# A change to a kernel

A Trainium2 kernel in Tile. Each change is traced through the code before it is run; then its result is given, and at the end why.

## The reference

~~~python
import jax, jax.numpy as jnp
from jax import lax
import numpy as np
D_MODEL = 1024
BATCH = 1
SEQ = 1024
DEPTH = 1
CONV_CH = D_MODEL
CONV_WIDTH = 31
N_HEADS = 16
HEAD_DIM = 64
ATTN_DIM = N_HEADS * HEAD_DIM
DILATION_GROUPS = ((128, 1), (512, 4), (2048, 16))
ATTN_BLOCK = 128
D_FF = 2816
FFN_CONV_WIDTH = 3
EPS = 1e-6
SPLITS = (2 * CONV_CH, 2 * CONV_CH + ATTN_DIM, 2 * CONV_CH + 2 * ATTN_DIM, 2 * CONV_CH + 3 * ATTN_DIM)
IN_COLS = 2 * CONV_CH + 3 * ATTN_DIM + 2 * D_MODEL
kernel_name = "hybrid_conformer_conv_dilated_attn_block"
def rms_norm(x, g):
    xf = x.astype(jnp.float32)
    xf = xf * lax.rsqrt(jnp.mean(xf * xf, axis=-1, keepdims=True) + EPS)
    return (xf * g.astype(jnp.float32)).astype(x.dtype)
def causal_depthwise_conv(u, w, b):
    width, ch = w.shape
    out = lax.conv_general_dilated(
        u, w[:, None, :].astype(u.dtype), window_strides=(1,), padding=[(width - 1, 0)],
        dimension_numbers=('NWC', 'WIO', 'NWC'), feature_group_count=ch)
    return out + b.astype(u.dtype)
def alibi_slopes(n_heads):
    return 2.0 ** (-8.0 * jnp.arange(1, n_heads + 1, dtype=jnp.float32) / n_heads)
def dilated_window_attention(q, k, v, slopes, window, dilation):
    B, S, H, Dh = q.shape
    n_back = window // dilation
    L = S // dilation
    nb = -(-L // ATTN_BLOCK)
    Lp = nb * ATTN_BLOCK
    def to_sub(t):
        t = t.reshape(B, L, dilation, H, Dh).transpose(0, 2, 1, 3, 4).reshape(B * dilation, L, H, Dh)
        t = jnp.pad(t, ((0, 0), (0, Lp - L), (0, 0), (0, 0)))
        return t.reshape(B * dilation, nb, ATTN_BLOCK, H, Dh)
    def with_prev(t):
        prev = jnp.pad(t, ((0, 0), (1, 0), (0, 0), (0, 0), (0, 0)))[:, :-1]
        return jnp.concatenate([prev, t], axis=2)
    qb = to_sub(q)
    kc = with_prev(to_sub(k))
    vc = with_prev(to_sub(v))
    scores = jnp.einsum('nbqhd,nbkhd->nbhqk', qb, kc)
    steps = (jnp.arange(ATTN_BLOCK)[:, None] + ATTN_BLOCK) - jnp.arange(2 * ATTN_BLOCK)[None, :]
    valid = (steps >= 0) & (steps <= n_back)
    first_block = (jnp.arange(nb) == 0)[:, None, None]
    prev_cols = (jnp.arange(2 * ATTN_BLOCK) < ATTN_BLOCK)[None, None, :]
    valid = valid[None] & ~(first_block & prev_cols)
    dist = (steps * dilation).astype(jnp.float32)
    scores = scores - slopes[:, None, None] * dist
    scores = jnp.where(valid[None, :, None], scores, -jnp.inf)
    m = jnp.max(scores, axis=-1, keepdims=True)
    p = jnp.exp(scores - m)
    den = jnp.sum(p, axis=-1)
    o = jnp.einsum('nbhqk,nbkhd->nbqhd', p, vc) / jnp.swapaxes(den, 2, 3)[..., None]
    lse = jnp.swapaxes(m[..., 0] + jnp.log(den), 2, 3)
    def from_sub(t):
        rest = t.shape[3:]
        t = t.reshape(B, dilation, Lp, *rest)[:, :, :L]
        return jnp.swapaxes(t, 1, 2).reshape(B, S, *rest)
    return from_sub(o), from_sub(lse)
def setup_inputs(seed: int = 0) -> dict:
    key = jax.random.key(seed)
    ks = jax.random.split(key, 18)
    f32 = jnp.float32
    def nrm(k, shape, scale):
        return jax.random.normal(k, shape, f32) * scale
    return {
        'x': nrm(ks[0], (BATCH, SEQ, D_MODEL), 1.0),
        'norm1_g': 1.0 + nrm(ks[1], (DEPTH, D_MODEL), 0.1),
        'w_in': nrm(ks[2], (DEPTH, D_MODEL, IN_COLS), D_MODEL ** -0.5),
        'gate_b': nrm(ks[3], (DEPTH, 2 * D_MODEL), 0.02),
        'conv_w': nrm(ks[4], (DEPTH, CONV_WIDTH, CONV_CH), CONV_WIDTH ** -0.5),
        'conv_b': nrm(ks[5], (DEPTH, CONV_CH), 0.02),
        'conv_norm_g': 1.0 + nrm(ks[6], (DEPTH, CONV_CH), 0.1),
        'w_conv_out': nrm(ks[7], (DEPTH, CONV_CH, D_MODEL), CONV_CH ** -0.5),
        'q_norm_g': 1.0 + nrm(ks[8], (DEPTH, HEAD_DIM), 0.1),
        'k_norm_g': 1.0 + nrm(ks[9], (DEPTH, HEAD_DIM), 0.1),
        'w_attn_out': nrm(ks[10], (DEPTH, ATTN_DIM, D_MODEL), ATTN_DIM ** -0.5),
        'w_out': nrm(ks[11], (DEPTH, D_MODEL, D_MODEL), D_MODEL ** -0.5),
        'norm2_g': 1.0 + nrm(ks[12], (DEPTH, D_MODEL), 0.1),
        'w_up': nrm(ks[13], (DEPTH, D_MODEL, 2 * D_FF), D_MODEL ** -0.5),
        'ffn_conv_w': nrm(ks[14], (DEPTH, FFN_CONV_WIDTH, 2 * D_FF), FFN_CONV_WIDTH ** -0.5),
        'ffn_conv_b': nrm(ks[15], (DEPTH, 2 * D_FF), 0.02),
        'w_down': nrm(ks[16], (DEPTH, D_FF, D_MODEL), D_FF ** -0.5),
    }
def reference(x, norm1_g, w_in, gate_b, conv_w, conv_b, conv_norm_g, w_conv_out,
              q_norm_g, k_norm_g, w_attn_out, w_out, norm2_g, w_up, ffn_conv_w,
              ffn_conv_b, w_down):
    B, S, _ = x.shape
    slopes = alibi_slopes(N_HEADS)
    for l in range(DEPTH):
        h = rms_norm(x, norm1_g[l])
        z = h @ w_in[l].astype(h.dtype)
        glu_in, q, k, v, gate_logits = jnp.split(z, SPLITS, axis=-1)
        a_val, a_gate = jnp.split(glu_in, 2, axis=-1)
        a = a_val * jax.nn.sigmoid(a_gate)
        a = causal_depthwise_conv(a, conv_w[l], conv_b[l])
        a = jax.nn.silu(rms_norm(a, conv_norm_g[l]))
        y_a = a @ w_conv_out[l].astype(a.dtype)
        q = rms_norm(q.reshape(B, S, N_HEADS, HEAD_DIM), q_norm_g[l]).astype(jnp.float32) * HEAD_DIM ** -0.5
        k = rms_norm(k.reshape(B, S, N_HEADS, HEAD_DIM), k_norm_g[l]).astype(jnp.float32)
        v = v.reshape(B, S, N_HEADS, HEAD_DIM).astype(jnp.float32)
        outs, lses = [], []
        for window, dilation in DILATION_GROUPS:
            o_g, lse_g = dilated_window_attention(q, k, v, slopes, window, dilation)
            outs.append(o_g)
            lses.append(lse_g)
        mix = jax.nn.softmax(jnp.stack(lses), axis=0)
        o = jnp.einsum('gbsh,gbshd->bshd', mix, jnp.stack(outs))
        o = o.astype(x.dtype).reshape(B, S, ATTN_DIM)
        y_b = o @ w_attn_out[l].astype(o.dtype)
        g = jax.nn.sigmoid(gate_logits + gate_b[l].astype(gate_logits.dtype))
        g_a, g_b = jnp.split(g, 2, axis=-1)
        x = x + (g_a * y_a + g_b * y_b) @ w_out[l].astype(x.dtype)
        h = rms_norm(x, norm2_g[l])
        u = causal_depthwise_conv(h @ w_up[l].astype(h.dtype), ffn_conv_w[l], ffn_conv_b[l])
        u_val, u_gate = jnp.split(u, 2, axis=-1)
        x = x + (jax.nn.silu(u_gate) * u_val) @ w_down[l].astype(x.dtype)
    return x
_drawn_inputs = setup_inputs
def setup_inputs(seed=0):
    import zlib
    import numpy as np
    out = dict(_drawn_inputs(seed))
    spreads = {}
    factors = {'gate_b': 8.0, 'conv_b': 4.126, 'q_norm_g': 4.121, 'k_norm_g': 3.58, 'ffn_conv_b': 4.043}
    for name, (base, spread) in spreads.items():
        noise = np.random.default_rng([zlib.crc32(name.encode()), seed]).standard_normal(out[name].shape)
        drawn = base * np.exp(spread * noise) if base else spread * noise
        out[name] = __import__('jax').numpy.asarray(drawn.astype(out[name].dtype))
    for name, factor in factors.items():
        out[name] = (out[name] * factor).astype(out[name].dtype)
    return out
~~~

## The kernel

This version passes the check below. Parts that the changes do not touch are left out, as marked.

~~~python
import itertools
from collections import deque
from contextlib import ExitStack
import numpy as np
import concourse.bass as bass
import concourse.bacc as bacc
import concourse.tile as tile
from concourse import mybir
from concourse.bass_utils import run_bass_kernel_spmd
from concourse.masks import make_identity
from concourse._compat import with_exitstack
F32 = mybir.dt.float32
F32R = mybir.dt.float32r
AF = mybir.ActivationFunctionType
ALU = mybir.AluOpType
AX = mybir.AxisListType
PSUM = bass.MemoryType.PSUM
DRAM = bass.MemoryType.DRAM
P = 128
D = 1024
T = 1024
KT = D // P
H = 16
DH = 64
DFF = 2816
FT = DFF // P
CW = 31
FW = 3
EPS = 1e-6
LAG = 2
WARM = 7
FRONT = (0, 1, 0, 0, 0, 0, 1, 1)
BEHIND = (0, 1, 0, 2, 2, 0, 1, 1)
BACK = 12
READ = 5
DEEP = 2
NEAR_END = 4
VALUES = 6
COPIES = (-1, 0, 1)
APART = (2, 3, 4, 5, 6)
# ... lines 41 to 47 stand in the diff
C_CB = C_CW + KT * CW
C_CG = C_CB + KT
C_GB = C_CG + KT
C_FW = C_GB + 2 * KT
C_FB = C_FW + 2 * FT * FW
C_QG = C_FB + 2 * FT
C_KG = C_QG + 1
C_N = C_KG + 1
@with_exitstack
def block_kernel(ctx: ExitStack, tc: tile.TileContext, x, xT, x0, g2, pack, mask,
                 w_first, w_ch, w_qkv, w_co, w_ao, w_o, w_up, w_down, out):
    nc = tc.nc
    act, dve, pool, pe, sp = nc.scalar, nc.vector, nc.gpsimd, nc.tensor, nc.sync
    cst = ctx.enter_context(tc.tile_pool(name="cst", bufs=1))
    wp = ctx.enter_context(tc.tile_pool(name="wp", bufs=1))
    psB = ctx.enter_context(tc.tile_pool(name="psB", bufs=4, space=PSUM))
    pairs_cm = tc.tile_pool(name="psA", bufs=2, space=PSUM)
    psA = [pairs_cm.__enter__()]
    dr = ctx.enter_context(tc.tile_pool(name="dr", bufs=1, space=DRAM))
    def big_ps(name):
        return psA[0].tile([P, T], F32, tag="A", name=name)
    def bank_ps(name):
        return psB.tile([P, 512], F32, tag="B", name=name)
    pk = cst.tile([P, C_N], F32, name="pk")
    ident = cst.tile([P, P], F32, name="ident")
    ones = cst.tile([P, P], F32, name="ones")
    mhalf = cst.tile([P, 8], F32, name="mhalf")
    few = cst.tile([P, 8], F32, name="few")
    qkg, warm = few[:, 0:1], few[:, 1:8]
    def split(hi, lo, src):
        act.activation(hi, src, AF.Copy)
        dve.tensor_tensor(out=lo, in0=src, in1=hi.bitcast(F32), op=ALU.subtract)
    def stage(src, name):
        raw = wp.tile([P, 1024], F32, tag="raw", bufs=4, name=f"raw_{name}")
        sp.dma_start(raw.rearrange("p (a b) -> p a b", a=src.shape[1]) if len(src.shape) == 3 else raw, src)
        return raw
    def wsplit(src, name):
        hi = wp.tile([P, 1024], F32R, tag="whi", bufs=4, name=f"hi_{name}")[:, : src.shape[1]]
        lo = wp.tile([P, 1024], F32R, tag="wlo", bufs=4, name=f"lo_{name}")[:, : src.shape[1]]
        split(hi, lo, src)
        return hi, lo
    def wpiece(src, name, raw=None):
        raw = stage(src, name) if raw is None else raw
# ... lines 91 to 107 left out
        for half in range(2):
# ... lines 109 to 111 left out
        half, c0 = tt // 4, (tt % 4) * P
# ... lines 113 to 131 left out
    dq, dk = ([dr.tile([P, 2, 4, T], F32R, name=f"{n}{i}") for i in range(2)] for n in ("dq", "dk"))
    dv = [dr.tile([T, 8, P], F32R, name=f"dv{i}") for i in range(2)]
    db12 = [dr.tile([P, 4, 512], F32R, name=f"db12_{i}") for i in range(2)]
    dgate = [dr.tile([P, T], F32, name=f"dgate{i}") for i in range(16)]
    da = dr.tile([P, KT, T], F32, name="da")
    dya = [dr.tile([P, T], F32, name=f"dya{i}") for i in range(8)]
    do_ = dr.tile([KT, 2, P, T], F32, name="do")
    dff = [dr.tile([P, T], F32, name=f"dff{i}") for i in range(FT)]
# ... lines 140 to 144 left out
    count = [0, 0, 0]
    marks = [0, 0]
    def ask_piece(hi, lo, src):
        pieces.append((hi, lo, src, count[2]))
        count[0] += 1
    half_done, highs = [], []
    def piece_low():
        while half_done:
            hi, lo, src = half_done.pop(0)
            dve.tensor_tensor(out=lo, in0=src, in1=hi.bitcast(F32), op=ALU.subtract)
            count[1] += 1
    def piece_high(age=0):
        if pieces and count[2] - pieces[0][3] >= age:
            hi, lo, src, _ = pieces.popleft()
            highs.append(act.activation(hi, src, AF.Copy))
            half_done.append((hi, lo, src))
# ... lines 161 to 164 left out
    def side_steps(hT, da, firsts, seconds):
# ... lines 166 to 174 left out
        def ask_conv(half, k):
# ... lines 176 to 178 left out
            marks[half] = count[0]
        def gate(c, half):
            def go(w):
# ... lines 182 to 189 left out
                for _ in range(KT - 1):
                    yield next(steps)
                next(steps)
# ... lines 193 to 196 left out
            uses.append((w_ch[16 + c], f"gt{c}", go))
        def conv_out(c, half):
            def go(w):
# ... lines 200 to 203 left out
                for _ in range(KT - 1):
                    yield next(steps)
                next(steps)
# ... lines 207 to 210 left out
            uses.append((w_co[c], f"co{c}", go))
        for half in (1, 0):
            for c in firsts:
                gate(c, half)
        for half in range(2):
# ... lines 216 to 226 left out
        for i, (_, n, go) in enumerate(uses):
            while len(got) < min(len(keys), keys.index(n) + 3):
# ... lines 229 to 232 left out
                got[keys[k]] = w, count[0]
# ... lines 234 to 236 left out
            while count[1] < need:
                one_piece()
            yield from go(w)
    def load_split(dst, src, half, name, ks=range(0, KT, 2)):
# ... lines 241 to 254 left out
    p1_cm = tc.tile_pool(name="ph1", bufs=1)
    p1 = p1_cm.__enter__()
    if True:
        def room(n, a):
            t = pT.tile([P, 2048], F32, tag=f"{n}{a}", name=f"room_{n}{a}")
            return [t[:, 0:1024], t[:, 1024:2048]]
        rooms = [t for n, a in (("t1", 0), ("t1", 1), ("t2", 0), ("t2", 1)) for t in room(n, a)]
        rooms4 = room("t4", 1)
        g1c = p1.tile([P, KT], F32, name="g1c")
        bias2 = p1.tile([P, KT], F32, name="bias2")
        xt_ = [[rooms4[i - 2] if i > 1 and not half else
                p1.tile([P, CW - 1 + T], F32, tag="apad", bufs=9, name=f"xT{half}_{i}") for i in range(4)]
               for half in range(2)]
        xts = [[t[:, 0 if i or half else KT :][:, 0:T].rearrange("p (a b) -> p a b", a=2) for i, t in enumerate(ts)]
# ... lines 269 to 271 left out
        of_piece = lambda ts, k: ts[k // 2][:, k % 2 * 512 : k % 2 * 512 + 512]
        raw0 = [wp.tile([P, 1024], F32, tag="raw", bufs=4, name=f"raw_gv{n}") for n in range(4)]
        def first_weights(k):
            for i, c in enumerate(sides(k)):
                sp.dma_start(of_piece(raw0, k)[:, c],
                             w_first[k].rearrange("p c -> (p c)").rearrange("(i p c) -> i p c", i=len(sides(k)), p=P)[i])
        for k in range(KT):
            if k:
                sp.dma_start(xk(0, k), xT[0, k])
            else:
                sp.dma_start(xt_[0][0][:, 0 : KT + 512], x0)
            first_weights(k)
        xn = [None] * 8
        def natural(tt):
            xn[tt] = rooms[tt - 2] if tt > 1 else p1.tile([P, CW - 1 + T], F32, tag="apad", bufs=9, name=f"xn_{tt}")[:, 0:T]
            return sp.dma_start(xn[tt], x[tt * P : (tt + 1) * P, :])
        for tt in range(4, 8):
            natural(tt)
        for i in range(4):
            sp.dma_start(xts[1][i], xT[1, 2 * i : 2 * i + 2].rearrange("k p t -> p k t"))
        for tt in range(2):
            natural(tt)
        pool.memset(ones, 1.0)
        make_identity(nc, ident)
        pool.memset(mhalf, -0.5)
        pool.tensor_copy(g1c, xt_[0][0][:, 0:KT])
        hT = hb_tiles(hb1, "hT")
        st1 = p1.tile([P, 2, 8], F32, name="st1")
        fr = p1.tile([P, 8], F32R, name="fr")
        ones_r = p1.tile([P, P], F32R, name="ones_r")
        def squares(tt):
            act.activation(xn[tt], xn[tt], AF.Square, accum_out=st1[:, 0, tt : tt + 1])
        def factors(half):
            c = slice(half * 4, half * 4 + 4)
            rstd_of(st1[:, 1, c], st1[:, 0, c], D, st1[:, 0, c])
        def spread(half):
            ps = bank_ps(f"psr_{half}")
            for i, dg in enumerate(dgs[half]):
                pe.matmul(ps, ones_r, dg, start=(i == 0), stop=(i == 1))
            return ps
# ... lines 312 to 318 stand in the diff
                                  in1=f.unsqueeze(2).to_broadcast([P, 4, P]), op=ALU.mult)
            dve.tensor_scalar(fr[:, c], st1[:, 1, c], 1.0, None, op0=ALU.mult)
            diagonal(dgs[half][0], fr[:, c].bitcast(F32))
            dve.tensor_tensor(out=st1[:, 1, c], in0=st1[:, 1, c], in1=fr[:, c].bitcast(F32), op=ALU.subtract)
            diagonal(dgs[half][1], st1[:, 1, c])
        rows = [None, None]
        def high(half, k, scale=None):
            kw = {} if scale is None else {"scale": scale}
            act.activation(hT[0][half][:, k, :], xk(half, k), AF.Copy, **kw)
        def raw_high(k):
            if k:
                high(0, k, g1c[:, k : k + 1])
            else:
                dve.tensor_scalar(hT[0][0][:, 0, :], xk(0, 0), xt_[0][0][:, 0:1], 1.0, op0=ALU.mult, op1=ALU.mult)
        def raw_low(k):
            dve.scalar_tensor_tensor(out=hT[1][0][:, k, :], in0=xk(0, k), scalar=g1c[:, k : k + 1],
                                     in1=hT[0][0][:, k, :].bitcast(F32), op0=ALU.mult, op1=ALU.subtract)
        def normed(half, k):
            dve.scalar_tensor_tensor(out=xk(half, k), in0=xk(half, k), scalar=g1c[:, k : k + 1],
                                     in1=rows[half], op0=ALU.mult, op1=ALU.mult)
        def low(half, k):
            return dve.tensor_tensor(out=hT[1][half][:, k, :], in0=xk(half, k), in1=hT[0][half][:, k, :].bitcast(F32),
                              op=ALU.subtract)
        wfirst = [[wp.tile([P, 1024], F32R, tag=t, bufs=4, name=f"{t}_gv{n}") for n in range(4)] for t in ("whi", "wlo")]
        def first_split(k):
            raw, hi, lo = (of_piece(t, k) for t in (raw0, *wfirst))
            for c in sides(k):
                act.activation(hi[:, c], raw[:, c], AF.Copy)
                dve.tensor_tensor(out=lo[:, c], in0=raw[:, c], in1=hi[:, c].bitcast(F32), op=ALU.subtract)
        glu0 = {}
        def pair(c, half, ks, passes, which):
            o = glu0[c, half][which]
            at = slice((2 * c + which) * P, (2 * c + which + 1) * P)
            for k in ks:
                for wa, ha in passes:
                    pe.matmul(o, of_piece(wfirst[wa], k)[:, at], hT[ha][half][:, k, :],
# ... lines 355 to 362 stand in the diff
            if half == 0:
                padded(c)
            a = apad[c][:, :, 15 + half * 256 : 15 + half * 256 + 256]
            g, v = glu0.pop((c, half))
            sg = rooms[6 + half][:, c * 512 : c * 512 + 512]
            if raw:
                dve.tensor_tensor(out=sg, in0=g, in1=rows[half], op=ALU.mult)
                act.activation(sg, sg, AF.Sigmoid)
                dve.tensor_tensor(out=a, in0=turns(v), in1=turns(rows[half]), op=ALU.mult)
                dve.tensor_tensor(out=a, in0=a, in1=turns(sg), op=ALU.mult)
            else:
                act.activation(sg, g, AF.Sigmoid)
                dve.tensor_tensor(out=a, in0=turns(v), in1=turns(sg), op=ALU.mult)
        def banks(c, half, big):
            if big:
                t = big_ps(f"glu_{c}_{half}")
                glu0[c, half] = t[:, 0:512], t[:, 512:1024]
            else:
                glu0[c, half] = [bank_ps(f"glu{n}_{c}_{half}") for n in "gv"]
        ENG = mybir.EngineType
        HH, HL, LH = ((0, 0),), ((0, 1),), ((1, 0),)
        a, b = range(4), range(4, 8)
        with tc.manual_schedule(engines={ENG.Activation, ENG.DVE, ENG.PE}):
            early = bank_ps("early")
            for _ in range(WARM):
                pe.matmul(early[:, 0:P], ones, ones, start=True, stop=True)
            act.activation(bias2, ones[:, 0:KT], AF.Copy)
            act.activation(ones_r, ones, AF.Copy)
            for k in range(KT):
                raw_high(k)
                raw_low(k)
                first_split(k)
            for c in range(2):
                banks(c, 0, True)
            for tt in range(4, 8):
                squares(tt)
            factors(1)
            diagonals(1)
            for k in range(KT):
# ... lines 402 to 427 left out
            pair(1, 1, a, HH + HL + LH, 0)
            spread0 = spread(0)
            rows[0] = p1.tile([P, T], F32, tag="sqacc", bufs=1, name="rb")[:, 0:512]
            act.activation(rows[0], spread0, AF.Copy)
            pair(1, 1, b, HH + HL + LH, 0)
            glu0[1, 1].append(bank_ps("gluv_1_1"))
            pair(1, 1, range(8), HH + HL + LH, 1)
            for c in range(2):
                gated(c, 0, True)
            gated(0, 1, False)
            normed(0, 0)
            for k in range(KT):
                high(0, k)
                if k < 7:
                    normed(0, k + 1)
                settled1 = low(0, k)
                if k == 0:
                    w2 = [wpiece(w_ch[10], "g2", raw2[0])]
                elif k == 2:
                    w2.append(wpiece(w_ch[2], "v2", raw2[1]))
                elif k == 4:
                    gated(1, 1, False)
        behind_norm = ctx.enter_context(ExitStack())
        behind_norm.enter_context(tc.issue_after(settled1.ins))
        dve.tensor_tensor(out=qkg, in0=pk[:, C_QG : C_QG + 1], in1=pk[:, C_KG : C_KG + 1], op=ALU.mult)
        dve.tensor_scalar(qkg, qkg, DH ** -0.5, None, op0=ALU.mult)
        behind_norm.close()
        for i in range(2):
            spill(db12[i], hT[i][1][:, 0:4, :])
        sqacc = p1.tile([P, T], F32, tag="sqacc", bufs=1, name="sqacc")
        taps = pk[:, C_CW : C_CW + KT * CW].rearrange("p (c j) -> p c j", c=KT)
        both = p1.tile([P, KT, 16], F32, name="both")
        conv_acc = []
        def conv_steps():
            dve.tensor_copy(both[:, :, 0:1], taps[:, :, 0:1])
            dve.tensor_tensor(out=both[:, :, 1:16], in0=taps[:, :, 2:31:2], in1=taps[:, :, 1:30:2], op=ALU.add)
            dve.tensor_scalar(bias2, pk[:, C_CB : C_CB + KT], 2.0, None, op0=ALU.mult)
            made = {}
            def begin(c):
# ... lines 467 to 488 stand in the diff
                dve.tensor_tensor(out=acc[:, 512:], in0=s_, in1=acc[:, 0:512], op=ALU.subtract)
                yield
# ... lines 491 to 506 stand in the diff
                    yield from join(7)
# ... lines 508 to 521 stand in the diff
                s_ = bank_ps(f"conv_s_{c}")
                made[c].append(s_)
# ... lines 524 to 534 stand in the diff
                    if i == 9 and c:
                        add_squares(c - 1)
# ... lines 537 to 545 stand in the diff
                next(steps, None)
        def conv_factors():
            pss = bank_ps("pss")
            for tt in range(8):
                pe.matmul(pss[:, tt : tt + 1], sqacc[:, tt * P : (tt + 1) * P], ones[:, 0:1], start=True, stop=True)
            rs8 = p1.tile([P, 8], F32, name="crs8")
            cs8 = p1.tile([P, 8], F32, name="css8")
# ... lines 553 to 559 stand in the diff
                if tt % 4 == 0:
                    psr = bank_ps(f"psr_{tt}")
# ... lines 562 to 571 stand in the diff
        left = [[hT[a][0][:, 4 * i : 4 * i + 4] for a in range(2)] for i in range(2)]
        b12 = [hT[a][1][:, 0:4] for a in range(2)]
        b22 = [hT[a][1][:, 4:8] for a in range(2)]
        sub, add = ALU.subtract, ALU.add
        tt_ = lambda o, a, b, op: dve.tensor_tensor(out=o, in0=a, in1=b, op=op)
        def token_sums(i):
            r11, r21, r12, r22 = (xts[half][2 * k + i] for half in range(2) for k in range(2))
            tt_(r11, r12, r11, sub)
            tt_(r12, r22, r12, sub)
            tt_(r22, r22, r11, sub)
        def token_form(n, i):
            src = xts[n == "t3" or n != "t1"][(n in ("t2", "t4")) * 2 + i]
            if n != "t3" and n not in form:
                form[n] = [pT.tile([P, 4, 512], F32R, tag=f"{n}{a}", name=f"g{n}{a}") for a in range(2)]
            dst = b12 if n == "t3" else form[n]
            split(*(t[:, 2 * i : 2 * i + 2] for t in dst), src)
        form = {}
        N = len(PAIRS)
        raws = [{} for _ in PAIRS]
        pw = [{} for _ in PAIRS]
        def load(n, which):
            raws[n][which] = stage(w_ch[PAIRS[n][which]], f"g{which}_{n}")
        def sums(n):
            v, g = raws[n][0], raws[n][1]
            s = raws[n][2] = wp.tile([P, 1024], F32, tag="raw", bufs=4, name=f"gs_{n}")
            (v0, v1), (g0, g1), (s0, s1) = ((t[:, 0:512], t[:, 512:]) for t in (v, g, s))
            tt_(s0, g0, g1, add)
            tt_(s1, s0, v0, sub)
            tt_(g0, v0, g0, sub)
            tt_(v1, v1, s1, sub)
        def parts(n, which, name):
            src = raws[n][which] if which != "s4" else raws[n][0][:, 512:]
            pw[n][name] = [four(t) for t in wsplit(src, f"{name}_{n}")]
        def pair_first(n):
            xz[n] = big_ps(f"gx_{n}")
            for i in range(2):
                product(xz[n][:, i * 512 : i * 512 + 512], *(t[:, 4 * i : 4 * i + 4] for t in pw[n]["v"]), *left[i], True)
        def begun(n):
            c11[n] = cst.tile([P, 512], F32, tag="f2", bufs=2, name=f"c11_{n}")
# ... lines 611 to 616 left out
        half_of = lambda c, half: apad[c][:, :, 15 + half * 256 : 15 + half * 256 + 256]
# ... lines 618 to 620 left out
        with tc.issue_after(settled1.ins), tc.manual_schedule(engines=hand):
# ... lines 622 to 646 left out
            pq = p1.tile([P, CW - 1 + T], F32, tag="apad", bufs=9, name="pq")
            c12, p5 = pq[:, 0:512], pq[:, 512:1024]
# ... lines 649 to 723 left out
        def qkv_head(ch, tt, ps):
# ... lines 725 to 734 left out
            act.activation(sq, ps, AF.Square)
# ... lines 736 to 741 left out
        def qkv_tail(ch, tt, qn):
            kind, g8 = ch % 3, ch // 3
            pt = psQ.tile([P, 512], F32, tag="T", bufs=1, name=f"qt_{ch}_{tt}")
# ... lines 745 to 769 left out
        def head_sums(n):
# ... lines 771 to 781 left out
            act.activation(sq, ps, AF.Square)
            dve.tensor_reduce(out=ss, in_=sq.rearrange("p (h d) -> p h d", h=8), axis=AX.X, op=ALU.add)
            rstd_of(rs, ss, DH, ss)
            sums_[n] = rs
        def head_norm(n):
            if n not in sums_:
                return
            psv = banks_[n].rearrange("p (h d) -> p h d", h=8)
            qn = norms_[n] = p1a.tile([P, 512], F32, tag="qn", bufs=3, name=f"qn_{n}")
            for h in range(8):
                act.activation(qn[:, h * DH : h * DH + DH], psv[:, h, :], AF.Copy, scale=sums_[n][:, h : h + 1])
        def head_turn(n):
            if n not in norms_:
                return
            (ch, tt), qn = divmod(n, 8), norms_[n]
            qkv_tail(ch, tt, qn)
        with tc.manual_schedule(engines=hand):
            wnow = [qkv_piece(0, j) for j in range(4)]
            for n in range(last):
                ch, tt = divmod(n, 8)
                kind, g8 = ch % 3, ch // 3
                if tt == 0 and n:
                    wnow = wnext
                if tt == 2 and ch < 5:
                    k2, g2_ = (ch + 1) % 3, (ch + 1) // 3
                    wqkv.append([stage(w_qkv[k2 * 2 + g2_, :, 2 * j : 2 * j + 2, :], f"qkv{ch + 1}_{j}") for j in range(4)])
                banks_[n] = psQ.tile([P, 512], F32, tag="Q", bufs=3, name=f"qkv_{ch}_{tt}")
                last_v = gemm_tok(banks_[n], hT, wnow, tt)
                if tt == 7 and ch < 5:
                    wnext = []
                    for j in range(3):
                        wnext.append(qkv_piece(ch + 1, j))
                    head_norm(n - 1)
                    conv(2)
                    wnext.append(qkv_piece(ch + 1, 3))
                    head_sums(n)
                else:
                    head_norm(n - 1)
                    conv(400 if n == TAIL_AT else CONV_V if kind == 2 else CONV_Q)
                    if n == TAIL_AT + 1:
                        rs8 = conv_factors()
# ... lines 823 to 831 stand in the diff
            hp, r, g8 = h // 2, (h % 2) * DH, h // 8
            q = p2.tile([P, T], F32R, tag="q", bufs=2, name=f"q_{h}")
            kk = p2.tile([P, 2, T], F32R, tag="kk", bufs=2, name=f"kk_{h}")
            m = p2.tile([P, 640], F32, tag="m", bufs=2, name=f"m_{h}")
            fetch(q, dq[g8].rearrange("p s c t -> (p s) c t")[2 * r : 2 * r + P, hp % 4, :])
            for s in range(2):
                fetch(kk[s:P:2], dk[g8][r : r + DH, :, hp % 4, :])
            queued[:] = [sp.dma_start(m, mask[h])]
            return q, kk[:, 0], kk[:, 1], m
        act.activation(warm, mhalf[:, 0:7], AF.Exp)
        p1a_cm.__exit__(None, None, None)
        p1_cm.__exit__(None, None, None)
        p2_cm = tc.tile_pool(name="ph2", bufs=1, reuse_waits="tile")
        p2 = p2_cm.__enter__()
        tiles = {0: head(0)}
    psQ_cm.__exit__(None, None, None)
    psH_cm = tc.tile_pool(name="psH", bufs=1, space=PSUM, reuse_waits="tile")
    psH = psH_cm.__enter__()
    p2b_cm = tc.tile_pool(name="ph2b", bufs=1, side="right", reuse_waits="tile")
    p2b = p2b_cm.__enter__()
    if True:
        gates = side_steps(hT, da, (), LATE)
        vals = {}
        laid = {}
        def ready2(tag, shape, dt, bufs, name):
            return laid.pop(tag) if tag in laid else p2b.tile(shape, dt, tag=tag, bufs=bufs, name=name)
        def values(h):
            v = p2b.tile([P, 8, P], F32R, tag="v", bufs=2, name=f"v_{h}")
            fetch(v, dv[h // 8].rearrange("(t p) h d -> p h t d", p=P)[:, h % 8])
            vf = p2b.tile([P, 4, P], F32R, tag="vf", bufs=2, name=f"vf_{h}")
            fetch(vf, dv[h // 8][0:512].rearrange("(j r) h d -> j h r d", r=4)[:, h % 8])
            vals[h] = v, vf
        lowest = lambda i: 0 if i < 4 else 3 if i == 4 else 4
        fourth_of = lambda t, r: t.rearrange("p (j r) -> p r j", r=4)[:, r]
        by_fourth = lambda t: t.rearrange("p (i a r) -> p i r a", r=4, a=32)
        far_q = p2b.tile([P, 512], F32R, name="far_q")
        far_k = p2b.tile([P, 4, 2, P], F32R, name="far_k")
        def by_residue(h, n):
            t = tiles[h][0][:, 512:] if n == 0 else tiles[h][n][:, 0:512]
# ... lines 871 to 878 left out
        def score_bank(at, name):
            return (psH.tile([P, 512], F32, tag="S", name=name) if at % 2 else
                    psH.tile([P, T], F32, tag="A", name=name)[:, 0:512])
        def score(h, tiles, units):
            q, kh, kl, m = tiles
            made = []
            if units == ("far",):
                return score_far(h, m)
            s = score_bank(at_[0], f"s_{h}_{units[0]}")
# ... lines 888 to 890 left out
            for i in units:
# ... lines 892 to 897 left out
                made.append((s[:, c], m[:, 512 - c.stop + c.start : 512], *pts[h, i]))
            for sc, mc, pt, st in made:
                least(pt, sc, mc, st[:, 0:1])
            return [u[2:] for u in made]
        def score_far(h, m):
            s = psH.tile([P, T], F32, tag="A", name=f"s_{h}_far").rearrange("p (r a j) -> p r a j", r=4, a=2)
# ... lines 904 to 947 left out
        def flip(h, half, group):
# ... lines 949 to 954 left out
            if group == ("far",):
                for r in range(4):
                    turn(r, pts[h, "far", r][0])
                    uses.append((("far", r), slice(r * P, (r + 1) * P)))
                c = slice(0, 512)
            else:
                used = []
                for kt in group:
# ... lines 963 to 968 left out
                    uses.append(((kt, slice((q0 - 4 * half) * P, (q1 - 4 * half) * P)), cols))
                    used.append(cols)
# ... lines 971 to 999 left out
        def fill(n):
            for _ in range(n):
                next(gates, None)
        hb2, o_sums, o_highs, settled_o = [], [], [], []
        def o_fetch(half, k):
            cs = slice(half * 512, half * 512 + 512)
            part = lambda i: do_[k : k + 2, i, :, cs].rearrange("k p t -> p k t")
            raw = stage(part(0), f"o_{half}{k}").rearrange("p (a b) -> p a b", a=2)
            hi, lo = (oT[i][half][:, k : k + 2, :] for i in range(2))
            fetch(lo, part(1))
            return raw, hi, lo
        def o_step(new):
            if o_highs:
                raw, hi, lo = o_highs.pop()
                settled_o.append(dve.tensor_tensor(out=lo, in0=raw, in1=hi.bitcast(F32), op=ALU.subtract))
            if o_sums:
                raw, hi, lo = o_sums.pop()
                act.activation(hi, raw, AF.Copy)
                o_highs.append((raw, hi, lo))
            if new:
                raw, hi, lo = new.pop(0)
                dve.tensor_tensor(out=raw, in0=raw, in1=lo.bitcast(F32), op=ALU.add)
                o_sums.append((raw, hi, lo))
# ... lines 1023 to 1025 left out
        late, done = [], None
        for tag, n, dt, bufs in (("pf", 512, F32, 2), ("p7", 512, F32, 2), ("p6", 384, F32, 2), ("p45", 512, F32, 2),
                                 ("p3", 512, F32, 2), ("p2", 384, F32, 2), ("p1", 256, F32, 2), ("p0", 128, F32, 2),
# ... lines 1029 to 1031 left out
        with tc.manual_schedule(engines={ENG.Activation, ENG.DVE, ENG.PE, ENG.Pool}):
# ... lines 1033 to 1035 left out
            for at in range(len(slots) + BACK + 1):
                count[2] += 1
# ... lines 1038 to 1040 left out
                if cur is not None:
# ... lines 1042 to 1056 left out
                for n, soon in enumerate(COPIES):
                    if at == 0 and soon < 0 or cur is not None and (at - soon) % 8 == 0 and at - soon < len(slots):
                        by_residue((at - soon) // 8 if at else 0, n)
                flips = []
                if BACK <= at < len(slots) + BACK:
                    fh, fhalf, fn = slots[at - BACK]
                    if FLIPS[fhalf][fn]:
                        flips.append(flip(fh, fhalf, FLIPS[fhalf][fn]))
                pend.append(flips)
                while len(pend) > (DEEP if at < len(slots) + NEAR_END else 1):
                    for w in pend.pop(0):
                        done = weigh(*w) or done
                late = []
                if done is not None:
                    result(*done)
                    done = None
# ... lines 1073 to 1077 left out
                if cur is not None and half == 0:
# ... lines 1079 to 1082 left out
                if at == len(slots):
                    p2_cm.__exit__(None, None, None)
                    hb2.append(ctx.enter_context(tc.tile_pool(name="hb2a", bufs=1, reuse_waits="tile")))
# ... lines 1086 to 1089 left out
                if at == len(slots) + BACK - 4:
                    heads.append(o_fetch(0, KT - 2))
# ... lines 1092 to 1104 left out
    hb2.append(ctx.enter_context(tc.tile_pool(name="hb2b", bufs=1, reuse_waits="tile")))
# ... lines 1106 to 1109 left out
    if True:
        for a in range(2):
            oT[a].append(hb2_tile([P, KT, 512], F32R, f"hb{a}1", f"oT{a}1"))
# ... lines 1113 to 1121 left out
        def merge(c, w, half, between=None):
# ... lines 1123 to 1135 left out
            with ExitStack() as behind:
                if between is not None:
# ... lines 1138 to 1143 left out
        def wo_piece(j, i, behind=None):
# ... lines 1145 to 1149 left out
            if behind is not None:
# ... lines 1151 to 1162 left out
        with ExitStack() as behind:
            wo_first.append(wo_piece(0, 2, behind))
            merged = merge(7, ws[3], 1, lambda b: wo_first.append(wo_piece(0, 3, b)))
# ... lines 1166 to 1197 left out
        def transpose_raw(src, tt):
            th, c0 = tt // 4, (tt % 4) * P
            wide = big_ps(f"tq_{tt}") if tt < 6 else None
            for kh in range(2):
                ps = bank_ps(f"tq_{tt}_{kh}") if wide is None else wide[:, kh * 512 : kh * 512 + 512]
                for j in range(4):
                    pe.transpose(ps[:, j * P : (j + 1) * P], src[:, 2 * kh, j * P : (j + 1) * P], ident)
                if wide is None:
                    act.activation(raws[th][:, kh, :, c0 : c0 + P], ps.rearrange("p (a b) -> p a b", a=4), AF.Copy)
            if wide is not None:
# ... lines 1208 to 1220 left out
        def wo_add(j, tt, x2, ps):
            dve.tensor_tensor(out=x2[:, j], in0=ps, in1=x2[:, j], op=ALU.add)
            sp.dma_start(dx2[tt][:, j * 512 : j * 512 + 512], x2[:, j])
            act.activation(ps, x2[:, j], AF.Square, accum_out=ss2[:, tt, j : j + 1])
# ... lines 1225 to 1242 left out
        for tt in range(4):
# ... lines 1244 to 1246 left out
            tails.append((x2, tt))
# ... lines 1248 to 1285 left out
        sub, add = ALU.subtract, ALU.add
# ... lines 1287 to 1291 left out
        with tc.manual_schedule(engines={ENG.Activation, ENG.DVE, ENG.PE}):
# ... lines 1293 to 1382 left out
            u0 = hb2_tile([P, 4, T], F32, tag="hb00", name="u_0")
# ... lines 1384 to 1393 left out
    if True:
        def up_end(f, u):
            for part in range(2):
                src, acc = u[:, part], u[:, 2 + part]
                ci = part * FT + f
                w = lambda j: pk[:, C_FW + ci * FW + j : C_FW + ci * FW + j + 1]
                act.activation(acc, src, AF.Identity, bias=pk[:, C_FB + ci : C_FB + ci + 1], scale=w(2))
                for d in (1, 2):
                    dve.scalar_tensor_tensor(out=acc[:, d:], in0=src[:, : T - d], scalar=w(2 - d), in1=acc[:, d:],
# ... lines 1403 to 1407 left out
        def up_rest(f, xz, sw, gw, s4):
            u = hb2_tile([P, 4, T], F32, tag=f"hb{f % 2}0", name=f"u_{f}")
# ... lines 1410 to 1432 left out
        def wload(k, j, fs, pl):
            raw = pl.tile([P, G * 512], F32, tag="raw" if pl is wp else "wr", bufs=4,
# ... lines 1435 to 1439 left out
        for f in range(FT):
            if f == FT - 1:
                for a, fs in enumerate(groups[:2]):
                    e = hb2_tile([P, 4, 1024], F32R, tag=f"hb{a}1", name=f"early{a}")
                    rooms.append(e[:, 3])
                    rooms0.append(e[:, 0])
# ... lines 1446 to 1448 left out
                    early.append((e[:, 1], e[:, 2]))
# ... lines 1450 to 1452 left out
            with tc.issue_after(settled.ins), tc.issue_after(formed.ins):
# ... lines 1454 to 1457 left out
                if f == 1:
                    ready.append((xz2,) + up_sums(2, stage(w_up[2], "uv2")))
                elif 2 < f + 1 < FT:
                    v, w = up_weights(f + 1)
                    ready.append((up_first(f + 1, w),) + up_sums(f + 1, v))
        p4_cm.__exit__(None, None, None)
        p4r_cm.__exit__(None, None, None)
    with tc.tile_pool(name="ph5", bufs=1, reuse_waits="tile") as p5_:
# ... lines 1466 to 1469 left out
        def gload(k, half, fs, dst=None):
            raw = dst if dst is not None else p5_.tile([P, G * 512], F32, tag="gr", bufs=4, name=f"gr{k}{half}_{fs[0]}")
# ... lines 1472 to 1480 left out
        def mac(banks, g, w, nf, start, stop, only=None, cols=slice(0, 512)):
            (gh, gl), (wh, wl) = g, w
            for n in range(4) if only is None else only:
# ... lines 1484 to 1489 left out
        sub, add = ALU.subtract, ALU.add
# ... lines 1491 to 1499 left out
        for fs in groups:
            if fs not in groups[:2]:
                w = wload(0, 0, fs, wp)
            elif fs is groups[1]:
                rs11 = [residual(0, n, 0) for n in range(4)]
            with tc.issue_after((last_u if fs is groups[-2] else copied).ins) if fs in groups[2:] else ExitStack():
                g = early.pop(0) if early else gsplit(gload(0, 0, fs), f"b11_{fs[0]}")
                first2.append((g, rooms0 if fs is groups[0] else rooms if fs is groups[1] else wsplit(w, f"a11_{fs[0]}")))
            if fs is groups[1]:
# ... lines 1509 to 1516 left out
            elif fs is not groups[0]:
                mac(X, *first2[-1], len(fs), False, fs is groups[-1])
        def emit(o, half, n, j, cols=slice(0, 512), queue=sp):
# ... lines 1520 to 1529 left out
        def part(n, fs):
            a, b = fs[0] * 512, (fs[-1] + 1) * 512
            return kept[n][0][:, a:b] if b <= SP else kept[n][1][:, a - SP : b - SP]
        for fs in groups:
            s2, t2 = part("s2", fs), part("t2", fs)
            first, last = fs is groups[0], fs is groups[-1]
# ... lines 1536 to 1546 left out
        for fs in groups:
            s2, t2 = part("s2", fs), part("t2", fs)
            first, last = fs is groups[0], fs is groups[-1]
# ... lines 1550 to 1566 left out
        for fs in groups:
            s2, t2 = part("s2", fs), part("t2", fs)
            first, last = fs is groups[0], fs is groups[-1]
# ... lines 1570 to 1580 left out
            if fs in groups[-2:]:
                ends.append((p2, p4, len(fs), last))
# ... lines 1583 to 1598 left out
        for banks, cols, queue in ((X, left, act), ([None] * 3 + [Y[0]], right, sp)):
            for i, (p2, p4, nf, last) in enumerate(ends):
                mac(banks, *p4, nf, i == 0 and cols is right, last, [3], cols)
# ... lines 1602 to 1604 left out
def _mask():
    def logs(dist, left=None):
        cnt = ((dist <= 128).astype(np.int64) + ((dist % 4 == 0) & (dist <= 512)) + (dist % 16 == 0)) * (dist >= 0)
        if left is not None:
# ... lines 1609 to 1616 left out
def _layout(a):
# ... lines 1618 to 1621 left out
    per = lambda v: v.reshape(-1, P).T
    pack = np.concatenate([
        a["conv_w"][0].reshape(CW, KT, P).transpose(2, 1, 0).reshape(P, -1),
# ... lines 1625 to 1649 left out
def kernel(**inputs):
# ... lines 1651 to 1654 left out
    out = nc.dram_tensor("out", (T, D), F32, kind="ExternalOutput").ap()
# ... lines 1656 to 1658 left out
    return r.results[0]["out"].reshape(1, T, D)
~~~

## The check

Each version is built for the chip and then run in the instruction-level simulator with its race detector on. The run must end, and the outputs must be finite and agree with the reference within bounds. A version can fail by a data race, a semaphore race, a deadlock, NaN or inf, wrong values, a read of memory that it has not written, or a refusal by the build. The simulator fills memory that was never written with NaN and refuses most reads of bytes that still belong to an earlier tile. Tile gives a tile its slot at its first write; tiles of one tag take their slots in the order in which the code first writes them, while other ready work may be reordered; a deadlock over slots is found when the kernel is built. The race detector takes semaphore waits and drains, with what follows from them, as order. Queue order serves between TensorE's matmuls and transposes, except in the row-tile case below; on another engine it does not order a compute instruction's write after an earlier compute instruction's read, whatever the distance. It also counts as data races, when nothing orders them, two engines on one PSUM bank and 32-partition quadrant, reads included; two matmuls from different row tiles of one tiling mode into one bank and quadrant; and two Pool instructions in which different Q7 cores both read or both write the same 16 partitions, the cores being counted from each operand's start partition. A wait on an engine's compute instruction covers its earlier compute instructions. Most reads of SBUF or PSUM bytes last written under another tensor's name are refused, padding included.

## Change 1, to the kernel above

~~~diff
--- before.py
+++ after.py
@@ -41,7 +41,7 @@
 START = (1, 1, 1, 1, 0, 0, 0, 0, 0, 0, 0, 0)
 TAIL = (1, 1)
 LATE = (12, 13, 14, 15)
-CONV_Q, CONV_V, TAIL_AT = 6, 7, 41
+CONV_Q, CONV_V, TAIL_AT = 3, 4, 36
 GLU = (3, 4, 5, 6, 7)
 PAIRS = tuple((8 + c, c) for c in GLU) + tuple((16 + i, 17 + i) for i in range(0, 12, 2))
 C_CW = 0
@@ -312,7 +312,7 @@
         dgs = {}
         def diagonals(half):
             c = slice(4 * half, 4 * half + 4)
-            dgs[half] = [p1.tile([P, 527], F32R, tag="csum", bufs=2, name=f"dg_{half}")[:, 0:512],
+            dgs[half] = [p1.tile([P, 527], F32R, tag="csum", bufs=1, name=f"dg_{half}")[:, 0:512],
                          p1.tile([P, T], F32R, tag="sqacc", bufs=1, name=f"dgl_{half}")[:, 0:512]]
             def diagonal(out, f):
                 dve.tensor_tensor(out=out.rearrange("p (a b) -> p a b", a=4), in0=ident.unsqueeze(1).to_broadcast([P, 4, P]),
@@ -355,8 +355,10 @@
                               start=(k == 0 and (wa, ha) == (0, 0)), stop=(k == 7 and (wa, ha) == (1, 0)))
         apad = []
         turns = lambda t: t.rearrange("p (m s) -> p s m", s=2)
+        apad_room = []
         def padded(c):
             a = p1.tile([P, CW - 1 + T], F32, tag="apad", bufs=9, name=f"apad_{c}")
+            apad_room.append(a)
             apad.append(a.rearrange("p (s m) -> p s m", s=2))
             pool.memset(apad[c][:, :, 0:15], 0.0)
         def gated(c, half, raw):
@@ -467,22 +469,20 @@
                 ze, zo = apad[c][:, 0], apad[c][:, 1]
                 e = bank_ps(f"conv_e_{c}")
                 o = p1.tile([P, 513], F32, tag="codd", bufs=2, name=f"codd_{c}")
-                z = p1.tile([P, 527], F32, tag="csum", bufs=2, name=f"csum_{c}")
-                pool.tensor_tensor(out=z, in0=ze, in1=zo, op=ALU.add)
                 act.activation(o, zo[:, 0:513], AF.Copy, scale=taps[:, c, 1:2])
                 act.activation(e, ze[:, 0:512], AF.Identity, bias=pk[:, C_CB + c : C_CB + c + 1],
                                scale=taps[:, c, 0:1])
-                made[c] = [e, o, z]
+                made[c] = [e, o, None]
             def tap(c, out_, src, i, w):
                 dve.scalar_tensor_tensor(out=out_, in0=src[:, i : i + 512], scalar=w, in1=out_, op0=ALU.mult, op1=ALU.add)
             def odd(c, i):
                 o, zo = made[c][1], apad[c][:, 1]
-                part = p1.tile([P, 513], F32, tag="cpart", bufs=2, name=f"cpart_{c}_{i}")
+                part = p1.tile([P, 513], F32, tag="cpart", bufs=3, name=f"cpart_{c}_{i}")
                 act.activation(part, zo[:, i : i + 513], AF.Copy, scale=taps[:, c, 2 * i + 1 : 2 * i + 2])
                 pool.tensor_tensor(out=o, in0=o, in1=part, op=ALU.add)
             def join(c):
-                e, o, z, s_ = made[c]
-                acc = p1.tile([P, CW - 1 + T], F32, tag="apad", bufs=9, name=f"cacc_{c}")[:, 0:T]
+                e, o, _, s_ = made[c]
+                acc = apad_room[c][:, 0:T]
                 dve.tensor_tensor(out=acc[:, 0:512], in0=e, in1=o[:, 0:512], op=ALU.add)
                 yield
                 pool.tensor_tensor(out=o[:, 0:512], in0=o[:, 0:512], in1=o[:, 1:513], op=ALU.subtract)
@@ -491,16 +491,18 @@
                 pool.tensor_tensor(out=acc[:, 512:], in0=acc[:, 512:], in1=o[:, 0:512], op=ALU.add)
                 conv_acc.append(acc)
             def squares(c):
-                acc, o, z = conv_acc[c], made[c][1], made[c][2]
+                acc, o = conv_acc[c], made[c][1]
                 if c == 0:
                     act.activation(sqacc, acc, AF.Square)
                 else:
                     act.activation(o[:, 0:512], acc[:, 0:512], AF.Square)
-                    act.activation(z[:, 0:512], acc[:, 512:], AF.Square)
+                    part = p1.tile([P, 513], F32, tag="cpart", bufs=3, name=f"csq_{c}")[:, 0:512]
+                    act.activation(part, acc[:, 512:], AF.Square)
+                    made[c].append(part)
             def add_squares(c):
                 if c:
                     pool.tensor_tensor(out=sqacc[:, 0:512], in0=sqacc[:, 0:512], in1=made[c][1][:, 0:512], op=ALU.add)
-                    pool.tensor_tensor(out=sqacc[:, 512:], in0=sqacc[:, 512:], in1=made[c][2][:, 0:512], op=ALU.add)
+                    pool.tensor_tensor(out=sqacc[:, 512:], in0=sqacc[:, 512:], in1=made[c][-1], op=ALU.add)
             begin(0)
             for c in range(9):
                 if c == 8:
@@ -508,14 +510,20 @@
                     squares(7)
                     add_squares(7)
                     return
-                e, o, z = made[c]
+                e, o, _ = made[c]
                 ze = apad[c][:, 0]
+                z = p1.tile([P, 527], F32, tag="csum", bufs=1, name=f"csum_{c}")
+                pool.tensor_tensor(out=z, in0=ze, in1=apad[c][:, 1], op=ALU.add)
+                done = itertools.count()
                 odds = iter(range(1, 15))
+                def step():
+                    if next(done) % 2 == 0:
+                        for n in itertools.islice(odds, 1):
+                            odd(c, n)
                 even = lambda i: tap(c, e, ze, i, taps[:, c, 2 * i : 2 * i + 1])
                 for i in range(1, 4):
                     even(i)
-                    for n in itertools.islice(odds, i % 2):
-                        odd(c, n)
+                    step()
                     yield
                 if c:
                     yield from join(c - 1)
@@ -524,11 +532,11 @@
                 act.activation(s_, z[:, 0:512], AF.Identity, bias=bias2[:, c : c + 1], scale=both[:, c, 0:1])
                 for i in range(4, 16):
                     even(i)
-                    for n in itertools.islice(odds, 1):
-                        odd(c, n)
+                    step()
                     yield
                     if i > 4:
                         tap(c, s_, z, i - 4, both[:, c, i - 4 : i - 3])
+                        step()
                         yield
                     if i == 7 and c:
                         squares(c - 1)
@@ -537,9 +545,11 @@
                         del made[c - 1]
                 for i in range(12, 16):
                     tap(c, s_, z, i, both[:, c, i : i + 1])
+                    step()
                     if i == 12 and c < 7:
                         begin(c + 1)
                     yield
+                assert next(odds, None) is None
         steps = conv_steps()
         def conv(n):
             for _ in range(n):
@@ -553,7 +563,8 @@
             rstd_of(rs8, pss[:, 0:8], D, cs8)
             return rs8
         def conv_spread(rs8):
-            dgs = p1.tile([P, CW - 1 + T], F32, tag="apad", bufs=9, name="dgs")[:, 0:T].rearrange("p (a b) -> p a b", a=8)
+            room = pq[:, 0:T]
+            dgs = room.rearrange("p (a b) -> p a b", a=8)
             dve.tensor_tensor(out=dgs, in0=ident.unsqueeze(1).to_broadcast([P, 8, P]),
                               in1=rs8.unsqueeze(2).to_broadcast([P, 8, P]), op=ALU.mult)
             for tt in range(8):
@@ -562,10 +573,11 @@
                 pe.matmul(psr[:, (tt % 4) * P : (tt % 4 + 1) * P], ones, dgs[:, tt, :], start=True, stop=True)
                 if tt % 4 == 3:
                     dve.tensor_copy(sqacc[:, (tt // 4) * 512 : (tt // 4) * 512 + 512], psr)
+            conv_acc.append(room)
         def conv_result(c):
             ct = conv_acc[c]
             dve.tensor_tensor(out=ct, in0=ct, in1=sqacc, op=ALU.mult)
-            ordered = conv_acc[c - 1] if c else p1.tile([P, CW - 1 + T], F32, tag="apad", bufs=9, name=f"ca_{c}")[:, 0:T]
+            ordered = conv_acc[c - 1]
             act.activation(turns(ordered), ct.rearrange("p (s m) -> p s m", s=2), AF.Silu,
                            scale=pk[:, C_CG + c : C_CG + c + 1])
             act.dma_start(da[:, c, :], ordered)
@@ -823,9 +835,8 @@
                     if n == TAIL_AT + 2:
                         conv_spread(rs8)
                     head_sums(n)
-                    if n > TAIL_AT + 2:
-                        for c in range(4) if n == TAIL_AT + 3 else range(4, 8) if n == TAIL_AT + 4 else ():
-                            conv_result(c)
+                for c in range(4) if n == TAIL_AT + 3 else range(4, 8) if n == TAIL_AT + 4 else ():
+                    conv_result(c)
                 head_turn(n - 2)
         queued = []
         def head(h):
~~~

### Trace

1. Hunks in order.
- Constants: `CONV_Q, CONV_V, TAIL_AT` go from 6, 7, 41 to 3, 4, 36.
- `diagonals`: tag `csum` goes from bufs 2 to 1, [P,527].
- `padded`: keeps the raw apad tile in `apad_room`.
- `begin`: the csum tile and its Pool add are removed; `made[c] = [e, o, None]`. `cpart` goes from 2 to 3 bufs.
- `join`: `acc` becomes `apad_room[c][:, 0:T]`, in place of a new apad tile.
- `squares`/`add_squares`: the second half goes to a `cpart` tile appended to `made[c]`.
- Main loop: csum is allocated at the start of trip c; odd taps are paced by `step()`; an assert is added.
- `conv_spread`: dgs lives in `pq[:, 0:T]`, then is appended to `conv_acc`.
- `conv_result`: `ordered = conv_acc[c - 1]`, with c=0 giving index -1.
- Call of `conv_result` moves out of the else branch.

2. Does the generator assert hold? Per trip c, `step()` calls: 3 for i=1..3, 12 for i=4..15 after `even`, 11 for i=5..15 after `tap`, 4 in the last loop: 30. Every even-numbered call takes one odd: calls 0,2,...,28, which is 15. `odds` has 14 items (1..14). All are used by call 26. In the order, call 26 is the first of the last loop (calls 26..29), so odd(c,14) is issued there. The assert after the loop finds None. It closes.

3. Step counts: does the conv finish before `conv_factors`? Yields per trip: 3 + (12 + 11) + 4 = 30, plus join. Printed join yields: one after the first add, one after the subtraction, and possibly more. `yield from join(c-1)` adds at least 2. Total for c=0..7 is about 240 + 7 joins + the final one, about 260. The call at n=TAIL_AT=36 is `conv(400)`, which drains everything. n=36: ch=4, tt=4, so the else branch runs. 37: tt=5, `conv_factors` in the else branch. 38: tt=6, `conv_spread`. 39: tt=7, ch=4<5, so the first branch; that branch has no conv_result, which is why the call moved out. n=39 runs conv_result 0..3, n=40 runs 4..7. `last` is not printed here, but the old TAIL_AT+4 = 45 had to be reached, so 40 is. At n=39 `conv(2)` draws from an exhausted generator: `next(steps, None)` is harmless. Later `conv` calls are too.

4. In-place acc: join(c-1) runs in trip c after the first three `even(i)`. It writes `apad_room[c-1][:, 0:T]`. Which readers of apad[c-1] remain? ze/zo are read by `even(c-1)`, the odd activations, the csum add and `begin(c-1)`. All were issued in trip c-1 or earlier (odd 14 at call 26). The z of trip c-1 is a separate tile. In program order every read precedes the join's writes; Tile tracks the WAR and adds waits. The joined acc covers columns 0:T of a tile with 1054 columns; both were viewed from the same tile, so the name stays the same. `join` itself reads e, o, s_ and the acc it has just written, and nothing of the old apad contents. It closes.

5. Pad columns: `apad[c]` was memset in 0:15 for both s, and `gated` (c = 0 and 1) or the writes through `half_of` (the others) fill 15..527, so all 2×527 are written. Acc writes 0:512 and 512:1024. No stale data.

6. made[c] shape: `made[c] = [e, o, None]`; trip c unpacks `e, o, _ = made[c]` before `made[c].append(s_)`; three items then. `join` unpacks four: `e, o, _, s_`, with s_ appended. join(c-1) runs at trip c, before `squares(c-1)` at i==7, which appends a fifth. Join is a generator; unpacking is at its first next. `add_squares(c-1)` at i==9 uses `made[c][-1]`, the part. For c-1=0 squares takes the sqacc branch and add_squares does nothing. `del made[c-1]` follows add_squares. For c=8: `join(7)`, `squares(7)`, `add_squares(7)`. Closes.

7. Does the `cpart` tag with 3 bufs deadlock? `csq` is written at i=7, by ACT, and read by Pool at i=9. Between: the steps at i=8 and i=9 (after even and tap). Steps per i are two, of which one takes an odd. With squares after the two steps of i=7, the odds between are: step at i=8 even, i=8 tap, i=9 even, i=9 tap: two odds. So allocations: csq, part A, part B, then add_squares. Three slots; the odds' parts are consumed by the Pool add issued straight after the activation. Slot of A reuses the cpart two before csq, whose Pool read is already issued. B reuses the one before csq. The next could reuse csq, after add_squares is issued. Before the `i == 9` test, both steps of i=9 have been issued, which is that count of two. No cycle. ACT waits on Pool for earlier adds only, and Pool waits only on earlier ACT.

8. csum with one slot: csum_c is first written at trip c's start by Pool, reading ze and zo. It needs csum_{c-1} released: last reader `tap(c-1, s_, z, 15)` on DVE, issued at the end of trip c-1. Trip c's Pool add precedes nothing DVE needs before that tap. The wait is on earlier work. But csum_{c-1} was also read by `squares` before; now it is not, so release falls before. Does a late reader exist? Old z for c-1 was written by squares(c-1) in trip c; replaced by `part`. Closes. The first csum_0 follows dg_0 and dg_1 in the same tag: dg tiles, `dg_1` written by `diagonals(1)` first, then `dg_0`. With one slot, dg_0's write must wait for `spread(1)`'s matmuls reading dg_1. The sibling `dgl` already has tag `sqacc` at bufs=1, so the same order (spread(1) issued before diagonals(0)) is already forced, on the same engine and by the same matmul group in `spread`. But is `dg` written before `dgl` in the same half? Yes: `diagonal(dgs[half][0]...)` precedes `dgs[half][1]`; in the old code dg_0 had a slot of its own and only dgl_0 had to wait for one. Under a manual schedule, PE's spread(1) depends on dg_1 and dgl_1, both earlier on DVE, so there is no cycle if the code issues spread(1) before diagonals(0) or not interposed; the old dgl_0 write required spread(1)'s release too, and DVE's queue blocks there just 3 instructions later. DVE instructions between dg_0 and dgl_0 are only fr and st1 work. `fr` feeds no PE. So no new cycle.

9. Is `sqacc` tag affected? `rows[0]` "rb" is a sqacc tile too; unchanged.

10. apad tag: 9 bufs. Earlier occupants: xT tiles, xn tiles, apad_0..7, pq, cacc, dgs, ca_0. Now the cacc tiles, dgs and ca_0 are gone; `pq` is a ninth. Eight apads + pq = 9 slots. apad_0..7 live until conv_result. pq was allocated earlier, used for `c12, p5`. Is any tag allocation after pq elsewhere? Not printed. Eight apads and pq fit in the nine slots, so these nine cannot contend with one another.

11. pq reuse: `pq` is assigned in the function body within `with`, later than `conv_spread`'s definition but before its call; closure of block_kernel's local, fine at run time. `pq[:, 0:T]` is written by dgs at n=38. c12 and p5 at that time: readers are in the pairs schedule before the qkv loop, tracked by Tile. Was pq released by another tile? The old code's tenth allocation of apad would recycle pq's slot after its last access, and Tile's release depends on all accessors, so the new accesses extend it. If any apad-tagged tile were first written after pq in omitted lines, count: padded(c) runs at c=0,1 early, others in the GLU stage; all must fit in 9 and all apads must now live on. The slots are taken by 8 apads + pq, exactly nine. xT and xn are dead by then: `xts[half]` are used by token_sums, in the apad slots (half 0: two tiles, half 1: four) plus xn_0, xn_1: 8, plus apad_0, which takes the ninth, apad_1 takes xn's. The apads from apad_3 on wait for the xts' release, as before; before the change no cacc had been written at that point unless conv steps ran in the pair stage. Ordering of pq relative to apads unchanged.

12. Does conv run before all apads exist? `begin(c)` reads apad[c] in the list; `begin(0)` at first conv call. In the old code cacc_c took freed slots. Unaffected, with less demand.

13. conv_result(0): `ordered = conv_acc[-1]`, conv_acc having 8 accs then `room` appended: room, all 1024 columns. dgs readers are the PE matmuls, tracked. ACT writes `turns(ordered)`: a p (s m) permuted view of 1024. Room is a slice, like the old. conv_result(c≥1) writes conv_acc[c-1], whose ACT read was earlier and tracked. DMA of `ordered` to da reads; conv_result(1) writes conv_acc[0], not room. conv_result(0)'s operation on ct=conv_acc[0] is read by ACT then overwritten. Fine. Index -1 requires conv_spread called prior: n=38 < 39.

14. PSUM tags: bank_ps (4 bufs): e, s_ for each c; begin(c+1) at the last loop's i==12 allocates e_{c+1} while e_c and s_c live. Live: e_c, s_c, e_{c+1}; s_{c+1} allocated after join(c). Does `begin(c+1)` before the last taps matter? Same as before. At n=37 `pss` and n=38 `psr` after conv. Closes.

15. odd's Pool add at trip c: `o` also gets `squares` writes at c-1's o; codd bufs 2: o_{c+1} is allocated by begin(c+1) in trip c's last loop; o_{c-1} last read by add_squares at i=9 of trip c. Closes. Odd(c,14) is issued at call 26, the same i==12 as begin, before it. join(c) follows next trip.

16. Pool-to-Pool pairs: `pool.tensor_tensor` operands all start at partition 0 with 128 partitions, so the Q7 cores work on the same partitions each; no cross-core reading. ACT writing `part` in F32 SBUF is legal. The csum add reads apad views [P,527], both SBUF.

17. Pacing: CONV_Q 3, CONV_V 4 to n=35 gives about 36×3.3, roughly 115 steps of ~260, less tt==7 slots, on top of the steps drawn in the pair stage; whatever is then left is drained at n=36. Under manual scheduling any steps left would stand ahead of `head_sums(36)` on ACT and DVE. PE work does not feed conv. conv_result at n=39 sits after wnext pieces; its DMA into da is read later by `ask_conv`.

18. Space: csum loses one slot of 2108 bytes, cpart gains one of 2052 bytes. Net smaller. Slightly less, so no refusal for space.

19. Weighing: the riskiest new access is the in-place `acc` in `apad_room[c]` and the `pq` room; both come after all printed readers in code order, the last being `odd(c, 14)` at call 26, and Tile adds the waits. The three-slot cpart closes by the count in step 7. No fault is found; omitted lines on pq and on where convs start leave a residue. The forecast is that it passes.

Verdict before the run: it passes the check (chance of passing: 82 in 100).

### Result

The version passed the check.

## Why change 1 passed

A near version produced NaN or inf:

~~~text
NonfiniteError: da_98 has 131072 nan elements, 100%
~~~

From that version to this one:

~~~diff
--- before.py
+++ after.py
@@ -836,7 +836,6 @@
                         conv_spread(rs8)
                     head_sums(n)
-                    if n > TAIL_AT + 2:
-                        for c in range(4) if n == TAIL_AT + 3 else range(4, 8) if n == TAIL_AT + 4 else ():
-                            conv_result(c)
+                for c in range(4) if n == TAIL_AT + 3 else range(4, 8) if n == TAIL_AT + 4 else ():
+                    conv_result(c)
                 head_turn(n - 2)
         queued = []
~~~

The easiest place to break is where `conv_result` is called after `TAIL_AT` drops from 41 to 36. The calls fall at n = 39 and n = 40. `divmod(39, 8)` gives ch 4, tt 7, so `if tt == 7 and ch < 5` takes the first branch. With 41 they fell at 44 and 45 (ch 5, tt 4 and 5), in the else branch. That protected the nested call in the earlier kernel.

The near version kept the call under `else:`. At n = 39 it was skipped, so `conv_result(0)` to `conv_result(3)` never ran, and `act.dma_start(da[:, c, :], ordered)` left channels 0 to 3 of `da` unwritten. The message reports 131072 NaN elements, 100%; 128 × 2 × 512 is one read of da by `ask_conv`, half the tokens of two channels, likely two of those four. That unwritten memory reads as NaN comes from the check; the rest comes from the code.

This version dedents `for c in range(4) if n == TAIL_AT + 3`, so both branches reach it and all eight channels are stored. n = 38 has already run `conv_spread`, whose `conv_acc.append(room)` makes `conv_acc[c - 1]` at c = 0 the `pq` room. The in-place `acc` is safe because `odd(c, 14)`, the last odd tap, is issued before `join(c)`, which runs one trip later.

The trace in hindsight. The forecast was right. Step 3 decided it: n = 39 enters the first branch, "which is why the call moved out".

Step 8 is false in "3 instructions later". After dg_0's `diagonal` comes one `st1` subtract, which reads `fr`, and then dgl_0's `diagonal`, so the write is two instructions later. It is also false that csum_{c-1} "was also read by `squares` before": the old `squares` wrote `z`, and `add_squares` read it.

Step 11 is false in "tenth allocation of apad would recycle pq's slot". By its own list of eight x tiles plus apad_0, the tenth is apad_1, before pq.

Steps 8, 10 and 11 rested on left-out lines for `spread(1)`, the order of apad tiles and pq's last readers. The pass settles these for the simulator; the chip is not run.

To carry over. When a constant such as `TAIL_AT` shifts work to other loop trips, compute the branch each new trip takes, and check that every channel of the DRAM tile is still stored before it is read.
